# A change to a kernel

A Trainium2 kernel in Tile for eight cores. Each change is traced through the code before it is run; then its result is given, and at the end why.

## The inputs

From the reference program:

~~~python
D_MODEL = 4096
BATCH = 1
SEQ = 256
DEPTH = 1
CHUNK = 64
Q_BLOCK = 128
RET_HEADS = 8
RET_HEAD_DIM = 256
RET_WIDTH = RET_HEADS * RET_HEAD_DIM
FOX_HEADS = 16
FOX_HEAD_DIM = 128
FOX_WIDTH = FOX_HEADS * FOX_HEAD_DIM
N_BRANCH = 2
ROPE_BASE = 10000.0
LN_EPS = 1e-5
DEEPNORM_ALPHA = (2.0 * DEPTH) ** 0.25
DEEPNORM_BETA = (8.0 * DEPTH) ** -0.25
COL_SIZES = (RET_WIDTH, RET_WIDTH, RET_WIDTH, RET_WIDTH,
             FOX_WIDTH, FOX_WIDTH, FOX_WIDTH, FOX_WIDTH,
             FOX_HEADS, N_BRANCH * D_MODEL)
IN_COLS = 4 * RET_WIDTH + 4 * FOX_WIDTH + FOX_HEADS + N_BRANCH * D_MODEL
kernel_name = "hybrid_retention_fox_gated_deepnorm"
_first_inputs = setup_float32
_narrow_inputs = setup_float32
~~~

The reference program's inputs, by name, type and shape, before any split over the cores:

~~~text
x: bfloat16 [1, 256, 4096]
ln_in_g: bfloat16 [4096]
ln_in_b: bfloat16 [4096]
w_in: bfloat16 [1, 4096, 24592]
b_gate: bfloat16 [1, 8192]
b_forget: bfloat16 [1, 16]
ret_norm_g: bfloat16 [1, 2048]
ret_norm_b: bfloat16 [1, 2048]
w_branch_ret: bfloat16 [1, 2048, 4096]
w_branch_fox: bfloat16 [1, 2048, 4096]
w_out: bfloat16 [1, 4096, 4096]
ln_post_g: bfloat16 [1, 4096]
ln_post_b: bfloat16 [1, 4096]
~~~

## The kernel

This version passes the check below.

~~~python
import math
import numpy as np
import ml_dtypes
import concourse.bass as bass
from concourse import mybir
F32 = mybir.dt.float32
BF16 = mybir.dt.bfloat16
ALU = mybir.AluOpType
ACTF = mybir.ActivationFunctionType
AX = mybir.AxisListType
S = 256
D = 4096
EPS = 1e-5
ALPHA = 2.0 ** 0.25
GROUP = [list(range(8))]
WARM = 9
def input_shard_spec():
    eight = ("core_a", "core_b", "hbm")
    return {
        "b_forget": (None, eight),
        "ret_norm_g": (None, eight),
        "ret_norm_b": (None, eight),
        "w_branch_ret": (None, None, eight),
        "w_branch_fox": (None, None, eight),
        "w_out": (None, None, eight),
        "ln_post_g": (None, eight),
        "ln_post_b": (None, eight),
    }
def _tables():
    half = 128
    inv = (10000.0 ** (-np.arange(half, dtype=np.float32) / half)).astype(np.float32)
    ang = inv[:, None] * np.arange(S, dtype=np.float32)[None, :]
    rope = np.stack([np.cos(ang), np.sin(ang)], axis=1).astype(np.float32)
    h = np.arange(8, dtype=np.float64)
    lg = np.log1p(-(2.0 ** (-5.0 - h)))
    l = np.arange(S)[:, None]
    j = np.arange(S)[None, :]
    ok = (l // 64) <= (j // 64)
    dec = np.exp(lg[:, None, None] * np.abs(l - j)[None]) * ok[None] / 16.0
    dec = dec.reshape(8, 2, 128, S).transpose(0, 2, 1, 3).reshape(8, 128, 2 * S).astype(np.float32)
    p = np.arange(128)
    same = (p[:, None] % 32 == p[None, :] % 32).astype(np.float32) / 4096.0
    dmask = (p[:, None] % 32 == np.arange(32)[None, :]).astype(np.float32) * 0.25
    cf = np.concatenate([same, dmask], axis=1)
    ident = np.eye(128)
    causal = np.where(p[None, :] <= p[:, None], 0.0, -1e30)
    cb = np.concatenate([ident, causal], axis=1).astype(ml_dtypes.bfloat16)
    sel = np.zeros((66, 256), ml_dtypes.bfloat16)
    for i in range(3):
        sel[32 * i, :128] = 1.0
        sel[32 * i + 1, 128:] = 1.0
    return rope, dec, cf, cb, sel
def kernel(tc, ins, outs):
    nc = tc.nc
    out = outs[0]
    rope_np, dec_np, cf_np, cb_np, sel_np = _tables()
    rope_d = nc.inline_tensor(rope_np, name="rope_tab")
    dec_d = nc.inline_tensor(dec_np, name="dec_tab")
    cf_d = nc.inline_tensor(cf_np, name="cf_tab")
    cb_d = nc.inline_tensor(cb_np, name="cb_tab")
    sel_d = nc.inline_tensor(sel_np, name="sel_tab")
    pid_sp = nc.sync.partition_id()
    x = ins["x"][:, :, :].rearrange("b s d -> (b s) d")
    w_in = ins["w_in"][:, :, :].rearrange("l k c -> (l k) c")
    w_in_v = w_in.rearrange("(j p k) c -> j p k c", j=4, p=128, k=8)
    from contextlib import ExitStack
    with ExitStack() as ctx:
        const = ctx.enter_context(tc.tile_pool(name="const", bufs=1))
        wpool = ctx.enter_context(tc.tile_pool(name="wpool", bufs=16))
        tmp = ctx.enter_context(tc.tile_pool(name="tmp", bufs=2))
        xsh = ctx.enter_context(tc.tile_pool(name="xsh", bufs=4))
        big = ctx.enter_context(tc.tile_pool(name="big", bufs=4))
        acc = ctx.enter_context(tc.tile_pool(name="acc", bufs=6, space=bass.MemoryType.PSUM))
        aux = ctx.enter_context(tc.tile_pool(name="aux", bufs=2, space=bass.MemoryType.PSUM))
        E = mybir.EngineType
        ctx.enter_context(tc.manual_schedule(engines={E.PE, E.DVE, E.Activation, E.SP}))
        pool_order = ExitStack()
        pool_order.enter_context(tc.manual_schedule(engines={E.Pool}))
        xin = [xsh.tile([128, 8, 256], BF16, name="xsh", tag="xsh") for j in range(4)]
        gcol_b = [const.tile([128, 4, 8], BF16, name=f"gcol_b{a}") for a in range(2)]
        def load_x(j, engs):
            for g in range(4):
                c0 = j * 1024 + g * 256
                src = x[:, c0:c0 + 256].rearrange("(tb i) c -> i tb c", i=32)
                engs[g % len(engs)].dma_start(out=xin[j][32 * g:32 * g + 32], in_=src)
                if j == 0 and g == 1:
                    nc.scalar.dma_start(out=gcol_b[0][:, 0], in_=gsrc[0][:, 0])
        def load_w(off, j, mul=256, cuts=(0, 8)):
            t = wpool.tile([128, 8, 256], BF16, name="wt", tag="wt")
            for a, b in zip(cuts, cuts[1:]):
                nc.sync.dma_start(out=t[:, a:b], in_=w_in_v[j, :, a:b, bass.ds(pid_sp * mul + off, 256)])
            return t
        QR, KR, VR, GR, QF, KF, VF, GF = [i * 2048 for i in range(8)]
        FL = 16384
        GT = 16400
        zero = tmp.tile([128, 512], BF16, name="zero", tag="cen")
        nc.vector.memset(zero[:], 0.0)
        ones = const.tile([128, 1], F32, name="ones")
        epsc = const.tile([128, 1], F32, name="epsc")
        nc.vector.memset(epsc[:], EPS)
        dummy = const.tile([128, 1], F32, name="dummy")
        gsrc = [ins[nm][:].rearrange("(j p k) -> p j k", j=4, p=128, k=8) for nm in ("ln_in_g", "ln_in_b")]
        onesb = const.tile([128, 128], BF16, name="onesb")
        wt0 = {}
        cf = const.tile([128, 160], F32, name="cf")
        for j in range(4):
            load_x(j, [nc.sync, nc.scalar, nc.scalar, nc.gpsimd] if j == 0 else [nc.sync])
            if j == 0:
                nc.gpsimd.dma_start(out=gcol_b[1][:, 0], in_=gsrc[1][:, 0])
                nc.gpsimd.memset(ones[:], 1.0)
                nc.gpsimd.memset(onesb[:], 1.0)
            if j == 1:
                for a in range(2):
                    nc.sync.dma_start(out=gcol_b[a][:, 1:4], in_=gsrc[a][:, 1:4])
            for b, off in enumerate((QR, KR, VR, GR)):
                wt0[b, j] = load_w(off, j, cuts=(0, 2, 8) if b == 0 else (0, 8))
            if j == 2:
                nc.sync.dma_start(out=cf[:], in_=cf_d[:, :])
        wq = {}
        for nm, off in (("qf", QF), ("kf", KF), ("vf", VF), ("gf", GF)):
            wq[nm] = [None] * 4
        dma = nc.sync.dma_start
        cb = const.tile([128, 256], BF16, name="cb")
        wq["qf"][0] = load_w(QF, 0)
        rope = const.tile([128, 2, 256], F32, name="rope")
        dma(out=rope[:], in_=rope_d[:, :, :])
        wq["qf"][1] = load_w(QF, 1)
        dma(out=cb[:], in_=cb_d[:, :])
        ident = cb[:, 0:128]
        causal = cb[:, 128:256]
        wq["qf"][2] = load_w(QF, 2)
        wq["qf"][3] = load_w(QF, 3)
        dec = const.tile([128, 2, 256], F32, name="dec")
        rn_b = const.tile([128, 2, 2], BF16, name="rn_b")
        wf2 = const.tile([128, 4, 8, 2], BF16, name="wf2")
        for j in range(4):
            dma(out=wf2[:, j], in_=w_in_v[j, :, :, bass.ds(pid_sp * 2 + FL, 2)])
        for j in range(4):
            wq["kf"][j] = load_w(KF, j)
        dma(out=dec[:].rearrange("p a b -> p (a b)"), in_=dec_d[bass.ds(pid_sp, 1), :, :].rearrange("o p c -> (o p) c"))
        for a, nm in enumerate(("ret_norm_g", "ret_norm_b")):
            dma(out=rn_b[:, a], in_=ins[nm][:, :].rearrange("l (h p) -> p (l h)", p=128))
        sel = const.tile([66, 256], BF16, name="sel")
        dma(out=sel[:], in_=sel_d[:, :])
        bf_b = const.tile([2, 1], BF16, name="bf_b")
        dma(out=bf_b[:], in_=ins["b_forget"][:, :].rearrange("l h -> h l"))
        bg_b = const.tile([128, 2, 4], BF16, name="bg_b")
        for j in range(4):
            wq["vf"][j] = load_w(VF, j)
        for a in range(2):
            dma(out=bg_b[:, a], in_=ins["b_gate"][0, bass.ds(pid_sp * 512 + a * 4096, 512)].rearrange("(c p) -> p c", p=128))
        xown = const.tile([128, 4, 256], BF16, name="xown")
        lnin_b2 = const.tile([128, 2, 256], BF16, name="lnin_b2")
        lnp_b2 = const.tile([128, 2, 256], BF16, name="lnp_b2")
        for h in range(2):
            ph = slice(64 * h, 64 * h + 64)
            dma(out=xown[ph], in_=x[:, bass.ds(pid_sp * 512 + h * 256, 256)].rearrange("(u t) c -> t u c", u=4))
            for a in range(2):
                dma(out=lnin_b2[ph, a, :], in_=ins[("ln_in_g", "ln_in_b")[a]][bass.ds(pid_sp * 512 + h * 256, 256)].unsqueeze(0).to_broadcast([64, 256]))
                dma(out=lnp_b2[ph, a, :], in_=ins[("ln_post_g", "ln_post_b")[a]][0:1, h * 256:h * 256 + 256].to_broadcast([64, 256]))
        for j in range(4):
            wq["gf"][j] = load_w(GF, j)
        wg = {}
        for br in range(2):
            for blk in range(2):
                wg[br, blk] = [load_w(GT + br * 4096 + blk * 256, j, mul=512) for j in range(4)]
        wbr = []
        for nm in ("w_branch_ret", "w_branch_fox"):
            v = ins[nm][:, :, :].rearrange("l (q k p) c -> (l q) p k c", q=4, k=4, p=128)
            lst = []
            for q in range(4):
                t = wpool.tile([128, 4, 512], BF16, name="wt", tag="wt")
                dma(out=t[:], in_=v[q])
                lst.append(t)
            wbr.append(lst)
        wo = []
        v = ins["w_out"][:, :, :].rearrange("l (q k p) c -> (l q) p k c", q=8, k=4, p=128)
        for q in range(8):
            t = wpool.tile([128, 4, 512], BF16, name="wt", tag="wt")
            dma(out=t[:], in_=v[q])
            wo.append(t)
        yr_all = big.tile([128, 8, 512], BF16, name="big", tag="big")
        yf_all = big.tile([128, 8, 512], BF16, name="big", tag="big")
        m_all = [big.tile([128, 8, 512], BF16, name="big", tag="big") for hf in range(2)]
        bs_all = [const.tile([128, 2, 8, 6], F32, name=f"bs_all{u}") for u in range(4)]
        cc = ctx.enter_context(tc.collective(replica_groups=GROUP, shared_outs=[yr_all[:], yf_all[:], m_all[0][:], m_all[1][:], *[b[:] for b in bs_all]], sems=15))
        def gather(i, dst, src):
            inc = cc.remote_dma_broadcast_einops(dst, src, remote_sem=cc.sems[i], repeat="R p f -> S p R f")
            cc.wait_inc(cc.sems[i], inc, acquire=[dst])
        warm = aux.tile([128, 512], F32, name="warm", tag="aux")
        for i in range(WARM):
            nc.tensor.matmul(warm[:], lhsT=zero[:, 0:128], rhs=zero[:], start=True, stop=True)
        nc.tensor.matmul(warm[:, 0:256], lhsT=zero[:, 0:128], rhs=zero[:, 0:256], start=True, stop=True)
        nc.scalar.activation(out=dummy[:], in_=epsc[:], func=ACTF.Sqrt)
        gcol = const.tile([128, 32], F32, name="gcol")
        xg = [const.tile([128, 8, 258], BF16, name=f"xg{j}") for j in range(4)]
        st = const.tile([128, 2, 4, 8], F32, name="st")
        nc.vector.tensor_copy(gcol[:, 0:8], gcol_b[0][:, 0])
        for a in (0, 1):
            nc.gpsimd.tensor_copy(xg[0][:, :, 256 + a], gcol_b[a][:, 0, :])
        def prepare(j):
            x32 = xin[j][:].bitcast(F32)
            plan = ("vp", "aa", "vp", "ap") if j == 0 else ("ap", "va", "pa", "pa")
            xts = {}
            def turn(k2):
                xts[k2] = tmp.tile([128, 256], F32, name="xt", tag="xt", bufs=4)
                nc.vector.transpose(out=xts[k2][:].rearrange("p (a b) -> p a b", b=32), in_=x32[:, :, k2:128:4])
            for k2 in range(4):
                if k2 not in xts:
                    turn(k2)
                if j > 0 and k2 == 0:
                    turn(1)
                if j == 1 and k2 == 0:
                    nc.gpsimd.tensor_copy(gcol[:, 8:32], gcol_b[0][:, 1:4].rearrange("p j k -> p (j k)"))
                if j > 0 and k2 == 0:
                    for a in range(2):
                        nc.gpsimd.tensor_copy(xg[j][:, :, 256 + a], gcol_b[a][:, j, :])
                xtb = xts[k2][:].bitcast(BF16).rearrange("p (t two) -> p t two", two=2)
                for par in range(2):
                    kk = k2 * 2 + par
                    g = gcol[:, j * 8 + kk:j * 8 + kk + 1]
                    o = xg[j][:, kk, 0:256]
                    who = plan[k2][par]
                    if who == "a":
                        nc.scalar.activation(out=o, in_=xtb[:, :, par], func=ACTF.Identity, scale=g)
                    else:
                        (nc.vector if who == "v" else nc.gpsimd).tensor_scalar(out=o, in0=xtb[:, :, par], scalar1=g, scalar2=0.0, op0=ALU.mult, op1=ALU.add)
            nc.vector.tensor_reduce(out=st[:, 0, j, :], in_=xin[j][:], axis=AX.X, op=ALU.add)
            for tb in range(8):
                junk = tmp.tile([128, 256], BF16, name="junk", tag="junk")
                nc.scalar.activation(out=junk[:], in_=xin[j][:, tb, :], func=ACTF.Square, accum_out=st[:, 1, j, tb:tb + 1])
        def mm_block(tiles_j, halves=2, hooks={}):
            res = []
            for hf in range(halves):
                ps = acc.tile([128, 258], F32, name="ps", tag="acc")
                res.append(ps)
            for j in range(4):
                for kk in range(8):
                    for hf in range(halves):
                        nc.tensor.matmul(res[hf][:], lhsT=tiles_j[j][:, kk, hf * 128:hf * 128 + 128], rhs=xg[j][:, kk, :], start=(j == 0 and kk == 0), stop=(j == 3 and kk == 7))
                if j in hooks:
                    hooks[j]()
            return res
        dmask = const.tile([128, 32], BF16, name="dmask")
        st2 = const.tile([128, 16], F32, name="st2")
        ps0 = [acc.tile([128, 258], F32, name="ps", tag="acc") for _ in range(6)] + [aux.tile([128, 258], F32, name="ps", tag="aux") for _ in range(2)]
        raw = []
        for j in range(4):
            prepare(j)
            if j == 3:
                nc.vector.tensor_reduce(out=st2[:].rearrange("p (a t) -> p a t", a=2), in_=st[:].rearrange("p a j t -> p a t j"), axis=AX.X, op=ALU.add)
            for b in range(4):
                for kk in range(8):
                    for hf in range(2):
                        if j == 3 and b == 2 and kk == 2 and hf == 0:
                            pst = acc.tile([128, 16], F32, name="pst", tag="acc")
                            nc.tensor.matmul(pst[:], lhsT=cf[:, 0:128], rhs=st2[:], start=True, stop=True)
                        nc.tensor.matmul(ps0[b * 2 + hf][:], lhsT=wt0[b, j][:, kk, hf * 128:hf * 128 + 128], rhs=xg[j][:, kk, :], start=(j == 0 and kk == 0), stop=(j == 3 and kk == 7))
                if j == 3 and b < 2:
                    raw.append(xsh.tile([128, 2, 258], F32, name="xsh", tag="xsh"))
                    for hf in range(2):
                        nc.scalar.copy(raw[b][:, hf, :], ps0[2 * b + hf][:])
        nc.gpsimd.tensor_copy(dmask[:], cf[:, 128:160])
        pool_order.close()
        ms = const.tile([128, 2, 8], F32, name="ms")
        sq = const.tile([128, 8], F32, name="sq")
        spread = tmp.tile([128, 2, 2, 8, 32], BF16, name="spread", tag="cen")
        mhl = const.tile([128, 2, 2, 8], BF16, name="mhl")
        mlo = const.tile([128, 2, 8], F32, name="mlo")
        def spread_of(a):
            nc.vector.tensor_copy(mhl[:, 0, a, :], ms[:, a, :])
            nc.vector.tensor_tensor(out=mlo[:, a, :], in0=ms[:, a, :], in1=mhl[:, 0, a, :], op=ALU.subtract)
            nc.vector.tensor_copy(mhl[:, 1, a, :], mlo[:, a, :])
            nc.vector.tensor_tensor(out=spread[:, :, a], in0=mhl[:, :, a, :].unsqueeze(3).to_broadcast([128, 2, 8, 32]), in1=dmask[:].unsqueeze(1).unsqueeze(1).to_broadcast([128, 2, 8, 32]), op=ALU.mult)
        nc.vector.tensor_scalar(out=ms[:, 0, :], in0=pst[:, 0:8], scalar1=-1.0, scalar2=None, op0=ALU.mult)
        nc.vector.tensor_tensor(out=sq[:], in0=ms[:, 0, :], in1=ms[:, 0, :], op=ALU.mult)
        nc.vector.tensor_tensor(out=sq[:], in0=pst[:, 8:16], in1=sq[:], op=ALU.subtract)
        nc.vector.tensor_scalar(out=sq[:], in0=sq[:], scalar1=0.0, scalar2=None, op0=ALU.max)
        nc.scalar.activation(out=sq[:], in_=sq[:], func=ACTF.Sqrt, bias=epsc[:])
        spread_of(0)
        nc.vector.reciprocal(out=ms[:, 1, :], in_=sq[:])
        spread_of(1)
        bc = const.tile([128, 2, 256], F32, name="bc")
        def broadcast_stats():
            pbc = acc.tile([128, 512], F32, name="pbc", tag="acc")
            for i in range(2):
                nc.tensor.matmul(pbc[:], lhsT=onesb[:], rhs=spread[:, i].rearrange("p a t i -> p (a t i)"), start=(i == 0), stop=(i == 1))
            nc.vector.tensor_copy(bc[:, 0, :], pbc[:, 0:256])
            nc.scalar.copy(bc[:, 1, :], pbc[:, 256:512])
        NMU = bc[:, 0, :]
        RS = bc[:, 1, :]
        def residual():
            col = const.tile([128, 4, 2], F32, name="col")
            for g in range(4):
                pg = slice(32 * g, 32 * g + 32)
                nc.gpsimd.tensor_copy(col[pg], ms[pg].rearrange("p a (u v) -> p u a v", v=2)[:, :, :, g % 2])
            hres = xsh.tile([128, 4, 256], F32, name="xsh", tag="xsh")
            for u in range(4):
                o = hres[:, u, :]
                nc.gpsimd.tensor_scalar(out=o, in0=xown[:, u, :], scalar1=col[:, u, 0:1], scalar2=col[:, u, 1:2], op0=ALU.add, op1=ALU.mult)
                nc.gpsimd.tensor_tensor(out=o, in0=o, in1=lnin_b2[:, 0, :], op=ALU.mult)
                nc.gpsimd.tensor_tensor(out=o, in0=o, in1=lnin_b2[:, 1, :], op=ALU.add)
                nc.gpsimd.tensor_scalar(out=o, in0=o, scalar1=ALPHA, scalar2=0.0, op0=ALU.mult, op1=ALU.add)
            return hres
        def unfold(pss, np_=128):
            gbs, ts, out_ = [], [], []
            for ps in pss:
                gb = tmp.tile([128, 2], F32, name="gb", tag="gb", bufs=6)
                nc.vector.tensor_copy(gb[:np_], ps[:np_, 256:258])
                gbs.append(gb)
            for ps, gb in zip(pss, gbs):
                t = tmp.tile([128, 256], F32, name="t", tag="unf", bufs=3)
                nc.vector.scalar_tensor_tensor(out=t[:np_], in0=NMU[:np_], scalar=gb[:np_, 0:1], in1=ps[:np_, 0:256], op0=ALU.mult, op1=ALU.add)
                ts.append(t)
            for t, gb in zip(ts, gbs):
                t2 = tmp.tile([128, 256], F32, name="t2", tag="unf2", bufs=3)
                nc.vector.tensor_tensor(out=t2[:np_], in0=t[:np_], in1=RS[:np_], op=ALU.mult)
                out_.append((t2, gb))
            return out_
        def biased(pss, names, dt=BF16, pool=const):
            res = []
            for (t2, gb), name in zip(unfold(pss), names):
                o = pool.tile([128, 256], dt, name=name, tag=name)
                nc.scalar.activation(out=o[:], in_=t2[:], func=ACTF.Identity, bias=gb[:, 1:2])
                res.append(o)
            return res
        def silu2(pss, names):
            un = unfold(pss)
            res, parts = [], []
            hbs = []
            for t2, gb in un:
                hb = tmp.tile([128, 1], F32, name="hb", tag="hb")
                nc.vector.tensor_scalar(out=hb[:], in0=gb[:, 1:2], scalar1=0.5, scalar2=None, op0=ALU.mult)
                hbs.append(hb)
            for (t2, gb), hb in zip(un, hbs):
                gg = tmp.tile([128, 256], F32, name="gg", tag="gg")
                nc.scalar.activation(out=gg[:], in_=t2[:], func=ACTF.Identity, bias=gb[:, 1:2])
                th = tmp.tile([128, 256], F32, name="th", tag="th")
                nc.scalar.activation(out=th[:], in_=t2[:], func=ACTF.Tanh, bias=hb[:], scale=0.5)
                parts.append((th, gg))
            def finish():
                for (th, gg), name in zip(parts, names):
                    o = const.tile([128, 256], BF16, name=name)
                    nc.vector.scalar_tensor_tensor(out=o[:], in0=th[:], scalar=1.0, in1=gg[:], op0=ALU.add, op1=ALU.mult)
                    res.append(o)
                return res
            return finish
        def rotate(ab, name):
            a, b = ab
            o = const.tile([128, 2, 256], BF16, name=name)
            C, Sn = rope[:, 0, :], rope[:, 1, :]
            uv = []
            for p, q in ((C, Sn), (Sn, C)):
                u = tmp.tile([128, 256], F32, name="u", tag="rotu")
                v = tmp.tile([128, 256], F32, name="v", tag="rotv")
                nc.gpsimd.tensor_tensor(out=v[:], in0=b[:], in1=q, op=ALU.mult)
                nc.vector.tensor_tensor(out=u[:], in0=a[:], in1=p, op=ALU.mult)
                uv.append((u, v))
            def finish():
                for half, op in enumerate((ALU.subtract, ALU.add)):
                    nc.vector.tensor_tensor(out=o[:, half, :], in0=uv[half][0][:], in1=uv[half][1][:], op=op)
                return o
            return finish
        def rows(vT, o, blk, pool=aux, tag="aux"):
            pt = pool.tile([128, 256], BF16, name="pt", tag=tag)
            for i in range(2):
                nc.tensor.transpose(pt[:, i * 128:i * 128 + 128], vT[i][:, blk * 128:blk * 128 + 128], ident)
            nc.vector.tensor_copy(o[:, blk, :], pt[:])
        psq = mm_block(wq["qf"], hooks={0: broadcast_stats})
        vrT = biased(ps0[4:6], ("vrT0", "vrT1"))
        gfin = silu2(ps0[6:8], ("sgr0", "sgr1"))
        qab = biased([raw[0][:, 0, :], raw[0][:, 1, :]], ("rota", "rotb"), F32, tmp)
        kab = biased([raw[1][:, 0, :], raw[1][:, 1, :]], ("rota", "rotb"), F32, tmp)
        qfin = rotate(qab, "qT")
        qT = qfin()
        kfin = rotate(kab, "kT")
        kT = kfin()
        sgr = gfin()
        wf = const.tile([128, 32, 32], BF16, name="wf")
        nc.gpsimd.memset(wf[:], 0.0)
        ncb = const.tile([128, 256], BF16, name="ncb")
        nc.gpsimd.memset(ncb[:], 0.0)
        nc.gpsimd.tensor_copy(wf[:, :, 0:2], wf2[:].rearrange("p j k h -> p (j k) h"))
        psf4 = acc.tile([128, 258], F32, name="psf4", tag="acc")
        for kt in range(32):
            q = kt % 4
            nc.tensor.matmul(psf4[32 * q:32 * q + 32, :], lhsT=wf[:, kt, :], rhs=xg[kt // 8][:, kt % 8, :], start=(kt < 4), stop=(kt >= 28))
        v_r = const.tile([128, 2, 256], BF16, name="v_r")
        for blk in range(2):
            rows(vrT, v_r, blk)
        psk = mm_block(wq["kf"])
        fpart = tmp.tile([2, 4, 258], F32, name="fpart", tag="cen")
        for q in range(4):
            nc.scalar.activation(out=fpart[:, q, :], in_=psf4[32 * q:32 * q + 2, :], func=ACTF.Copy)
        fs = const.tile([2, 258], F32, name="fs")
        for q in range(2):
            nc.gpsimd.tensor_tensor(out=fpart[:, 2 * q, :], in0=fpart[:, 2 * q, :], in1=fpart[:, 2 * q + 1, :], op=ALU.add)
        nc.gpsimd.tensor_tensor(out=fs[:], in0=fpart[:, 0, :], in1=fpart[:, 2, :], op=ALU.add)
        qfT = biased(psq, ("qfT0", "qfT1"))
        sT = const.tile([128, 2, 256], BF16, name="sT")
        for lb in range(2):
            j0 = lb * 128
            pss = acc.tile([128, 256], F32, name="pss", tag="acc")
            for dh in range(2):
                nc.tensor.matmul(pss[:, j0:256], lhsT=kT[:, dh, lb * 128:lb * 128 + 128], rhs=qT[:, dh, j0:256], start=(dh == 0), stop=(dh == 1))
            nc.vector.tensor_tensor(out=sT[:, lb, j0:256], in0=pss[:, j0:256], in1=dec[:, lb, j0:256], op=ALU.mult)
        psv = mm_block(wq["vf"])
        ((ft2, fgb),) = unfold([fs], 2)
        bff = const.tile([2, 1], F32, name="bff")
        nc.vector.tensor_tensor(out=bff[:], in0=bf_b[:], in1=fgb[0:2, 1:2], op=ALU.add)
        z = tmp.tile([2, 256], F32, name="z", tag="rotu")
        nc.vector.tensor_scalar(out=z[:], in0=ft2[0:2, :], scalar1=bff[:], scalar2=None, op0=ALU.add)
        za = tmp.tile([2, 256], F32, name="za", tag="rotv")
        nc.scalar.activation(out=za[:], in_=z[:], func=ACTF.Abs)
        nc.scalar.activation(out=za[:], in_=za[:], func=ACTF.Exp, scale=-1.0)
        kfT = biased(psk, ("kfT0", "kfT1"))
        nc.vector.tensor_scalar(out=za[:], in0=za[:], scalar1=1.0, scalar2=None, op0=ALU.add)
        nc.scalar.activation(out=za[:], in_=za[:], func=ACTF.Ln)
        rn = const.tile([128, 2, 2], F32, name="rn")
        nc.vector.tensor_scalar(out=rn[:], in0=rn_b[:], scalar1=0.5, scalar2=None, op0=ALU.mult)
        nc.scalar.activation(out=dummy[:], in_=epsc[:], func=ACTF.Sqrt)
        pso = []
        for jb in range(2):
            ps = aux.tile([128, 256], F32, name="pso", tag="aux")
            for lb in range(jb + 1):
                nc.tensor.matmul(ps[:], lhsT=sT[:, lb, jb * 128:jb * 128 + 128], rhs=v_r[:, lb, :], start=(lb == 0), stop=(lb == jb))
            pso.append(ps)
        psgf = mm_block(wq["gf"])
        nc.vector.scalar_tensor_tensor(out=z[:], in0=z[:], scalar=0.0, in1=za[:], op0=ALU.min, op1=ALU.subtract)
        cum = tmp.tile([2, 256], F32, name="cum", tag="rota")
        one2 = tmp.tile([2, 256], F32, name="one2", tag="rotb")
        nc.gpsimd.memset(one2[:], 1.0)
        nc.vector.tensor_tensor_scan(out=cum[:], data0=one2[:], data1=z[:], initial=0.0, op0=ALU.mult, op1=ALU.add)
        yn = const.tile([128, 2, 256], BF16, name="yn")
        mv = tmp.tile([128, 2, 2], F32, name="mv", tag="mv")
        rv = tmp.tile([128, 2], F32, name="rv", tag="rv")
        bsr = [tmp.tile([128, 6], F32, name="bs", tag="bs") for _ in range(2)]
        for jb in range(2):
            nc.vector.bn_stats(out=bsr[jb][:], in_=pso[jb][:])
        for jb in range(2):
            nc.vector.bn_aggr(out=mv[:, jb, :], in_=bsr[jb][:])
        nc.scalar.activation(out=rv[:], in_=mv[:, :, 1], func=ACTF.Sqrt, bias=epsc[:])
        vfT = biased(psv, ("vfT0", "vfT1"))
        nc.vector.reciprocal(out=rv[:], in_=rv[:])
        for jb in range(2):
            nc.vector.tensor_scalar(out=yn[:, jb, :], in0=pso[jb][:], scalar1=mv[:, jb, 0:1], scalar2=rv[:, jb:jb + 1], op0=ALU.subtract, op1=ALU.mult)
        ncum = tmp.tile([2, 256], F32, name="ncum", tag="rotu")
        nc.vector.tensor_scalar(out=ncum[:], in0=cum[:], scalar1=-math.sqrt(128.0), scalar2=None, op0=ALU.mult)
        for i in range(3):
            nc.vector.tensor_copy(ncb[32 * i:32 * i + 2, :], ncum[:])
            if i < 2:
                nc.vector.tensor_tensor(out=ncum[:], in0=ncum[:], in1=ncb[32 * i:32 * i + 2, :], op=ALU.subtract)
        yr = const.tile([128, 2, 256], BF16, name="yr")
        for eh in range(2):
            pt = aux.tile([128, 256], BF16, name="pt", tag="aux")
            for jb in range(2):
                nc.tensor.transpose(pt[:, jb * 128:jb * 128 + 128], yn[:, jb, eh * 128:eh * 128 + 128], ident)
            ya = tmp.tile([128, 256], F32, name="ya", tag="ya")
            nc.vector.tensor_scalar(out=ya[:], in0=pt[:], scalar1=rn[:, 0, eh:eh + 1], scalar2=rn[:, 1, eh:eh + 1], op0=ALU.mult, op1=ALU.add)
            nc.vector.tensor_tensor(out=yr[:, eh, :], in0=ya[:], in1=sgr[eh][:], op=ALU.mult)
        gather(0, yr_all[:], yr[:].rearrange("p a t -> p (a t)"))
        v_f = const.tile([128, 2, 256], BF16, name="v_f")
        for blk in range(2):
            rows(vfT, v_f, blk, acc, "acc")
        sc = 128.0 ** -0.5
        yf = const.tile([128, 2, 256], BF16, name="yf")
        pT = [const.tile([128, 2, 256], BF16, name=f"pT{h}") for h in range(2)]
        bg = const.tile([128, 2, 4], F32, name="bg")
        nc.vector.tensor_copy(bg[:], bg_b[:])
        gate = {}
        gtile = {}
        def logits_mm(h):
            Ls = []
            for qb in range(2):
                n = (qb + 1) * 128
                L = acc.tile([128, 256], F32, name="L", tag="acc")
                nc.tensor.matmul(L[:, 0:n], lhsT=qfT[h][:, qb * 128:qb * 128 + 128], rhs=kfT[h][:, 0:n], start=True, stop=False)
                nc.tensor.matmul(L[:, n - 128:n], lhsT=ident, rhs=causal, start=False, stop=False, skip_group_check=True)
                nc.tensor.matmul(L[:, 0:n], lhsT=sel[:, h * 128:h * 128 + 128], rhs=ncb[0:66, 0:n], start=False, stop=True)
                Ls.append(L)
            return Ls
        def softmax(Ls):
            mx = [tmp.tile([128, 1], F32, name="mx", tag="mx") for _ in range(2)]
            sm = [tmp.tile([128, 1], F32, name="sm", tag="sm") for _ in range(2)]
            rs = [tmp.tile([128, 1], F32, name="rs", tag="rs") for _ in range(2)]
            pe = [tmp.tile([128, 256], F32, name="pe", tag="pe") for _ in range(2)]
            pb = [tmp.tile([128, 256], BF16, name="pb", tag="pb") for _ in range(2)]
            for qb in range(2):
                nc.vector.tensor_reduce(out=mx[qb][:], in_=Ls[qb][:, 0:(qb + 1) * 128], axis=AX.X, op=ALU.max)
            for qb in range(2):
                nc.vector.tensor_scalar(out=mx[qb][:], in0=mx[qb][:], scalar1=-sc, scalar2=None, op0=ALU.mult)
            for qb in range(2):
                n = (qb + 1) * 128
                nc.scalar.activation(out=pe[qb][:, 0:n], in_=Ls[qb][:, 0:n], func=ACTF.Exp, bias=mx[qb][:], scale=sc, accum_out=sm[qb][:])
            for qb in range(2):
                nc.vector.reciprocal(out=rs[qb][:], in_=sm[qb][:])
            for qb in range(2):
                n = (qb + 1) * 128
                nc.vector.tensor_scalar(out=pb[qb][:, 0:n], in0=pe[qb][:, 0:n], scalar1=rs[qb][:], scalar2=0.5, op0=ALU.mult, op1=ALU.mult)
            return pb
        def probs_t(h, pbs):
            for qb in range(2):
                pt = aux.tile([128, 256], BF16, name="pt", tag="aux")
                for kb in range(qb + 1):
                    nc.tensor.transpose(pt[:, kb * 128:kb * 128 + 128], pbs[qb][:, kb * 128:kb * 128 + 128], ident)
                nc.vector.tensor_copy(pT[h][:, 0:qb + 1, qb * 128:qb * 128 + 128], pt[:, 0:(qb + 1) * 128].rearrange("p (k t) -> p k t", t=128))
        def weigh(h):
            pso = aux.tile([128, 256], F32, name="pso2", tag="aux")
            for qb in range(2):
                for kb in range(qb + 1):
                    nc.tensor.matmul(pso[:, qb * 128:qb * 128 + 128], lhsT=v_f[:, kb, h * 128:h * 128 + 128], rhs=pT[h][:, kb, qb * 128:qb * 128 + 128], start=(kb == 0), stop=(kb == qb), skip_group_check=True)
            nc.vector.tensor_tensor(out=yf[:, h, :], in0=pso[:], in1=sgf[h][:], op=ALU.mult)
        def gate_evac(br, blk, psx):
            if br not in gtile:
                gtile[br] = xsh.tile([128, 4, 256], F32, name="xsh", tag="xsh")
            un = unfold(psx)
            hbs = []
            for i in range(2):
                hb = tmp.tile([128, 1], F32, name="hb", tag="hb")
                nc.vector.tensor_scalar(out=hb[:], in0=un[i][1][:, 1:2], scalar1=bg[:, br, blk * 2 + i:blk * 2 + i + 1], scalar2=0.5, op0=ALU.add, op1=ALU.mult)
                hbs.append(hb)
            for i in range(2):
                c = blk * 2 + i
                gate[br, c] = gtile[br][:, c, :]
                nc.scalar.activation(out=gate[br, c], in_=un[i][0][:], func=ACTF.Tanh, bias=hbs[i][:], scale=0.5)
        ps00 = mm_block(wg[0, 0])
        sgf = silu2(psgf, ("sgf0", "sgf1"))()
        hres = residual()
        L0 = logits_mm(0)
        gate_evac(0, 0, ps00)
        L1 = logits_mm(1)
        ps01 = mm_block(wg[0, 1])
        pb0 = softmax(L0)
        pb1 = softmax(L1)
        ps10 = mm_block(wg[1, 0], hooks={0: lambda: probs_t(0, pb0), 1: lambda: probs_t(1, pb1), 2: lambda: (weigh(0), weigh(1))})
        gather(1, yf_all[:], yf[:].rearrange("p a t -> p (a t)"))
        gate_evac(0, 1, ps01)
        gate_evac(1, 0, ps10)
        ps11 = mm_block(wg[1, 1])
        ysrc = (yr_all, yf_all)
        for hf in range(2):
            mine = const.tile([128, 4, 128], BF16, name=f"mine{hf}")
            def branch(br, c):
                ps = acc.tile([128, 128], F32, name="pbr", tag="acc")
                for kt in range(16):
                    R, a = kt // 2, kt % 2
                    nc.tensor.matmul(ps[:], lhsT=wbr[br][kt // 4][:, kt % 4, c * 128:c * 128 + 128], rhs=ysrc[br][:, R, a * 256 + hf * 128:a * 256 + hf * 128 + 128], start=(kt == 0), stop=(kt == 15))
                return ps
            order = [(0, 0), (0, 1), (0, 2), (0, 3), (1, 0), (1, 1), (1, 2), (1, 3)] if hf == 0 else [(br, c) for c in range(4) for br in range(2)]
            held = {}
            for br, c in order:
                held[br, c] = branch(br, c)
                if hf == 0 and (br, c) == (0, 0):
                    gate_evac(1, 1, ps11)
                if br == 0:
                    continue
                ma = tmp.tile([128, 128], F32, name="ma", tag="ma")
                mb = tmp.tile([128, 128], F32, name="mb", tag="mb")
                nc.vector.scalar_tensor_tensor(out=ma[:], in0=gate[0, c][:, hf * 128:hf * 128 + 128], scalar=1.0, in1=held[0, c][:], op0=ALU.add, op1=ALU.mult)
                nc.vector.scalar_tensor_tensor(out=mb[:], in0=gate[1, c][:, hf * 128:hf * 128 + 128], scalar=1.0, in1=held[1, c][:], op0=ALU.add, op1=ALU.mult)
                nc.vector.tensor_tensor(out=mine[:, c, :], in0=ma[:], in1=mb[:], op=ALU.add)
            gather(2 + hf, m_all[hf][:], mine[:].rearrange("p a t -> p (a t)"))
        land = [t[:].rearrange("p r f -> p (r f)")[:, 2048 * i:2048 * i + 2048].rearrange("p (r f) -> p r f", r=8) for t in (yr_all, yf_all) for i in range(2)]
        nc.scalar.activation(out=dummy[:], in_=epsc[:], func=ACTF.Sqrt)
        rr = xsh.tile([128, 4, 256], F32, name="xsh", tag="xsh")
        def share_stats(u, bs):
            sem = cc.sems[4 + u]
            inc = cc.remote_dma_broadcast_einops(bs_all[u][:, 0], bs[:], remote_sem=sem, repeat="R p f -> S p R f")
            for h in range(2):
                inc += cc.remote_dma_broadcast_einops(bs_all[u][64 - 64 * h:128 - 64 * h, 1], bs[64 * h:64 * h + 64], remote_sem=sem, repeat="R p f -> S p R f")
            cc.wait_inc(sem, inc, acquire=[bs_all[u][:]])
        with tc.manual_schedule(engines={E.Pool}):
            for u in range(4):
                r = rr[:, u, :]
                for g in range(2):
                    ps = acc.tile([128, 128], F32, name="po", tag="acc")
                    for kt in range(32):
                        R, c = kt // 4, kt % 4
                        k0 = c * 128 + 64 * (u % 2)
                        for h in range(2):
                            nc.tensor.matmul(ps[64 * h:64 * h + 64, :], lhsT=m_all[u // 2][:, R, k0:k0 + 64], rhs=wo[R][:, c, h * 256 + g * 128:h * 256 + g * 128 + 128], start=(kt == 0), stop=(kt == 31))
                    sl = slice(g * 128, g * 128 + 128)
                    nc.vector.scalar_tensor_tensor(out=r[:, sl], in0=ps[:], scalar=0.5, in1=hres[:, u, sl], op0=ALU.mult, op1=ALU.add)
                bs = const.tile([128, 6], F32, name=f"bsl{u}")
                nc.vector.bn_stats(out=bs[:], in_=r)
                share_stats(u, bs)
                mv = const.tile([128, 2], F32, name=f"mvp{u}")
                nc.vector.bn_aggr(out=mv[:], in_=bs_all[u][:].rearrange("p a r c -> p (a r c)"))
                sd = const.tile([128, 1], F32, name=f"sd{u}")
                nc.scalar.activation(out=sd[:], in_=mv[:, 1:2], func=ACTF.Sqrt, bias=epsc[:])
                cen = tmp.tile([128, 256], F32, name="cen", tag="cen")
                ob = const.tile([128, 256], BF16, name=f"ob{u}")
                nc.vector.scalar_tensor_tensor(out=cen[:], in0=r, scalar=mv[:, 0:1], in1=lnp_b2[:, 0, :], op0=ALU.subtract, op1=ALU.mult)
                nc.vector.reciprocal(out=sd[:], in_=sd[:])
                nc.vector.scalar_tensor_tensor(out=ob[:], in0=cen[:], scalar=sd[:], in1=lnp_b2[:, 1, :], op0=ALU.mult, op1=ALU.add)
                if u < 1:
                    gather(8 + u, land[u], ob[:])
                else:
                    for h in range(2):
                        gather(7 + 2 * u + h, land[u][64 * h:64 * h + 64], ob[64 * h:64 * h + 64])
                with tc.If(pid_sp == 0):
                    for h in range(2):
                        nc.sync.dma_start(out=out[0, 64 * u:64 * u + 64, :].rearrange("t (r c) -> t r c", c=512)[:, :, 256 * h:256 * h + 256], in_=land[u][64 * h:64 * h + 64])
~~~

## The check

Each version is built for the chip and then run in the instruction-level simulator with its race detector on. The run must end, and the outputs must be finite and agree with the reference within bounds. A version can fail by a data race, a semaphore race, a deadlock, NaN or inf, wrong values, a read of memory that it has not written, or a refusal by the build. The simulator fills memory that was never written with NaN and refuses most reads of bytes that still belong to an earlier tile. Tile gives a tile its slot at its first write; tiles of one tag take their slots in the order in which the code first writes them, while other ready work may be reordered; a deadlock over slots is found when the kernel is built. The race detector takes semaphore waits and drains, with what follows from them, as order. Queue order serves between TensorE's matmuls and transposes, except in the row-tile case below; on another engine it does not order a compute instruction's write after an earlier compute instruction's read, whatever the distance. It also counts as data races, when nothing orders them, two engines on one PSUM bank and 32-partition quadrant, reads included; two matmuls from different row tiles of one tiling mode into one bank and quadrant; and two Pool instructions in which different Q7 cores both read or both write the same 16 partitions, the cores being counted from each operand's start partition. A wait on an engine's compute instruction covers its earlier compute instructions. Most reads of SBUF or PSUM bytes last written under another tensor's name are refused, padding included.

## Change 1, to the kernel above

~~~diff
--- before.py
+++ after.py
@@ -17,7 +17,6 @@
 def input_shard_spec():
     eight = ("core_a", "core_b", "hbm")
     return {
-        "b_forget": (None, eight),
         "ret_norm_g": (None, eight),
         "ret_norm_b": (None, eight),
         "w_branch_ret": (None, None, eight),
@@ -40,15 +39,16 @@
     dec = dec.reshape(8, 2, 128, S).transpose(0, 2, 1, 3).reshape(8, 128, 2 * S).astype(np.float32)
     p = np.arange(128)
     same = (p[:, None] % 32 == p[None, :] % 32).astype(np.float32) / 4096.0
-    dmask = (p[:, None] % 32 == np.arange(32)[None, :]).astype(np.float32) * 0.25
+    dmask = (p[:, None] % 32 == np.arange(32)[None, :]).astype(np.float32)
     cf = np.concatenate([same, dmask], axis=1)
     ident = np.eye(128)
     causal = np.where(p[None, :] <= p[:, None], 0.0, -1e30)
     cb = np.concatenate([ident, causal], axis=1).astype(ml_dtypes.bfloat16)
-    sel = np.zeros((66, 256), ml_dtypes.bfloat16)
-    for i in range(3):
-        sel[32 * i, :128] = 1.0
-        sel[32 * i + 1, 128:] = 1.0
+    sel = np.zeros((8, 80, 256), ml_dtypes.bfloat16)
+    for r in range(8):
+        for i in range(3):
+            sel[r, 32 * i + 2 * r, :128] = 1.0
+            sel[r, 32 * i + 2 * r + 1, 128:] = 1.0
     return rope, dec, cf, cb, sel
 def kernel(tc, ins, outs):
     nc = tc.nc
@@ -60,6 +60,7 @@
     cb_d = nc.inline_tensor(cb_np, name="cb_tab")
     sel_d = nc.inline_tensor(sel_np, name="sel_tab")
     pid_sp = nc.sync.partition_id()
+    pid_pool = nc.gpsimd.partition_id()
     x = ins["x"][:, :, :].rearrange("b s d -> (b s) d")
     w_in = ins["w_in"][:, :, :].rearrange("l k c -> (l k) c")
     w_in_v = w_in.rearrange("(j p k) c -> j p k c", j=4, p=128, k=8)
@@ -100,7 +101,7 @@
         nc.vector.memset(epsc[:], EPS)
         dummy = const.tile([128, 1], F32, name="dummy")
         gsrc = [ins[nm][:].rearrange("(j p k) -> p j k", j=4, p=128, k=8) for nm in ("ln_in_g", "ln_in_b")]
-        onesb = const.tile([128, 128], BF16, name="onesb")
+        onesb = const.tile([64, 128], BF16, name="onesb")
         wt0 = {}
         cf = const.tile([128, 160], F32, name="cf")
         for j in range(4):
@@ -132,17 +133,16 @@
         wq["qf"][3] = load_w(QF, 3)
         dec = const.tile([128, 2, 256], F32, name="dec")
         rn_b = const.tile([128, 2, 2], BF16, name="rn_b")
-        wf2 = const.tile([128, 4, 8, 2], BF16, name="wf2")
-        for j in range(4):
-            dma(out=wf2[:, j], in_=w_in_v[j, :, :, bass.ds(pid_sp * 2 + FL, 2)])
+        wf = const.tile([128, 4, 16], BF16, name="wf")
+        dma(out=wf[:], in_=w_in_v[:, :, bass.ds(pid_sp, 1), FL:FL + 16].rearrange("j p o c -> p j (o c)"))
         for j in range(4):
             wq["kf"][j] = load_w(KF, j)
         dma(out=dec[:].rearrange("p a b -> p (a b)"), in_=dec_d[bass.ds(pid_sp, 1), :, :].rearrange("o p c -> (o p) c"))
         for a, nm in enumerate(("ret_norm_g", "ret_norm_b")):
             dma(out=rn_b[:, a], in_=ins[nm][:, :].rearrange("l (h p) -> p (l h)", p=128))
-        sel = const.tile([66, 256], BF16, name="sel")
-        dma(out=sel[:], in_=sel_d[:, :])
-        bf_b = const.tile([2, 1], BF16, name="bf_b")
+        sel = const.tile([80, 256], BF16, name="sel")
+        dma(out=sel[:], in_=sel_d[bass.ds(pid_sp, 1), :, :].rearrange("o p c -> (o p) c"))
+        bf_b = const.tile([16, 1], BF16, name="bf_b")
         dma(out=bf_b[:], in_=ins["b_forget"][:, :].rearrange("l h -> h l"))
         bg_b = const.tile([128, 2, 4], BF16, name="bg_b")
         for j in range(4):
@@ -183,7 +183,7 @@
         yf_all = big.tile([128, 8, 512], BF16, name="big", tag="big")
         m_all = [big.tile([128, 8, 512], BF16, name="big", tag="big") for hf in range(2)]
         bs_all = [const.tile([128, 2, 8, 6], F32, name=f"bs_all{u}") for u in range(4)]
-        cc = ctx.enter_context(tc.collective(replica_groups=GROUP, shared_outs=[yr_all[:], yf_all[:], m_all[0][:], m_all[1][:], *[b[:] for b in bs_all]], sems=15))
+        cc = ctx.enter_context(tc.collective(replica_groups=GROUP, shared_outs=[yr_all[:], yf_all[:], m_all[0][:], m_all[1][:], *[b[:] for b in bs_all]], sems=16))
         def gather(i, dst, src):
             inc = cc.remote_dma_broadcast_einops(dst, src, remote_sem=cc.sems[i], repeat="R p f -> S p R f")
             cc.wait_inc(cc.sems[i], inc, acquire=[dst])
@@ -264,14 +264,12 @@
         pool_order.close()
         ms = const.tile([128, 2, 8], F32, name="ms")
         sq = const.tile([128, 8], F32, name="sq")
-        spread = tmp.tile([128, 2, 2, 8, 32], BF16, name="spread", tag="cen")
-        mhl = const.tile([128, 2, 2, 8], BF16, name="mhl")
-        mlo = const.tile([128, 2, 8], F32, name="mlo")
+        spread = tmp.tile([64, 2, 8, 32], BF16, name="spread", tag="cen")
+        mhl = const.tile([64, 2, 8], BF16, name="mhl")
         def spread_of(a):
-            nc.vector.tensor_copy(mhl[:, 0, a, :], ms[:, a, :])
-            nc.vector.tensor_tensor(out=mlo[:, a, :], in0=ms[:, a, :], in1=mhl[:, 0, a, :], op=ALU.subtract)
-            nc.vector.tensor_copy(mhl[:, 1, a, :], mlo[:, a, :])
-            nc.vector.tensor_tensor(out=spread[:, :, a], in0=mhl[:, :, a, :].unsqueeze(3).to_broadcast([128, 2, 8, 32]), in1=dmask[:].unsqueeze(1).unsqueeze(1).to_broadcast([128, 2, 8, 32]), op=ALU.mult)
+            nc.vector.tensor_copy(mhl[:, a, :], ms[0:64, a, :])
+            nc.vector.tensor_tensor(out=mhl[32:64, a, :], in0=ms[32:64, a, :], in1=mhl[32:64, a, :], op=ALU.subtract)
+            nc.vector.tensor_tensor(out=spread[:, a], in0=mhl[:, a, :].unsqueeze(2).to_broadcast([64, 8, 32]), in1=dmask[0:64].unsqueeze(1).to_broadcast([64, 8, 32]), op=ALU.mult)
         nc.vector.tensor_scalar(out=ms[:, 0, :], in0=pst[:, 0:8], scalar1=-1.0, scalar2=None, op0=ALU.mult)
         nc.vector.tensor_tensor(out=sq[:], in0=ms[:, 0, :], in1=ms[:, 0, :], op=ALU.mult)
         nc.vector.tensor_tensor(out=sq[:], in0=pst[:, 8:16], in1=sq[:], op=ALU.subtract)
@@ -283,8 +281,7 @@
         bc = const.tile([128, 2, 256], F32, name="bc")
         def broadcast_stats():
             pbc = acc.tile([128, 512], F32, name="pbc", tag="acc")
-            for i in range(2):
-                nc.tensor.matmul(pbc[:], lhsT=onesb[:], rhs=spread[:, i].rearrange("p a t i -> p (a t i)"), start=(i == 0), stop=(i == 1))
+            nc.tensor.matmul(pbc[:], lhsT=onesb[:], rhs=spread[:].rearrange("p a t i -> p (a t i)"), start=True, stop=True)
             nc.vector.tensor_copy(bc[:, 0, :], pbc[:, 0:256])
             nc.scalar.copy(bc[:, 1, :], pbc[:, 256:512])
         NMU = bc[:, 0, :]
@@ -376,27 +373,34 @@
         kfin = rotate(kab, "kT")
         kT = kfin()
         sgr = gfin()
-        wf = const.tile([128, 32, 32], BF16, name="wf")
-        nc.gpsimd.memset(wf[:], 0.0)
         ncb = const.tile([128, 256], BF16, name="ncb")
         nc.gpsimd.memset(ncb[:], 0.0)
-        nc.gpsimd.tensor_copy(wf[:, :, 0:2], wf2[:].rearrange("p j k h -> p (j k) h"))
+        xs = tmp.tile([128, 4, 258], BF16, name="xs", tag="ya")
+        for j in range(4):
+            nc.gpsimd.tensor_copy(xs[:, j, :], xg[j][:, bass.ds(pid_pool, 1), :].rearrange("p o n -> p (o n)"))
         psf4 = acc.tile([128, 258], F32, name="psf4", tag="acc")
-        for kt in range(32):
-            q = kt % 4
-            nc.tensor.matmul(psf4[32 * q:32 * q + 32, :], lhsT=wf[:, kt, :], rhs=xg[kt // 8][:, kt % 8, :], start=(kt < 4), stop=(kt >= 28))
+        for j in range(4):
+            nc.tensor.matmul(psf4[32 * j:32 * j + 16, :], lhsT=wf[:, j, :], rhs=xs[:, j, :], start=True, stop=True)
         v_r = const.tile([128, 2, 256], BF16, name="v_r")
         for blk in range(2):
             rows(vrT, v_r, blk)
         psk = mm_block(wq["kf"])
-        fpart = tmp.tile([2, 4, 258], F32, name="fpart", tag="cen")
+        fpart = tmp.tile([16, 4, 258], F32, name="fpart", tag="cen")
         for q in range(4):
-            nc.scalar.activation(out=fpart[:, q, :], in_=psf4[32 * q:32 * q + 2, :], func=ACTF.Copy)
-        fs = const.tile([2, 258], F32, name="fs")
+            nc.scalar.activation(out=fpart[:, q, :], in_=psf4[32 * q:32 * q + 16, :], func=ACTF.Copy)
+        fs = const.tile([16, 258], F32, name="fs")
         for q in range(2):
             nc.gpsimd.tensor_tensor(out=fpart[:, 2 * q, :], in0=fpart[:, 2 * q, :], in1=fpart[:, 2 * q + 1, :], op=ALU.add)
         nc.gpsimd.tensor_tensor(out=fs[:], in0=fpart[:, 0, :], in1=fpart[:, 2, :], op=ALU.add)
         qfT = biased(psq, ("qfT0", "qfT1"))
+        ((ft, fgb),) = unfold([fs], 16)
+        fz = const.tile([16, 256], F32, name="fz")
+        nc.vector.tensor_scalar(out=fz[:], in0=ft[0:16, :], scalar1=fgb[0:16, 1:2], scalar2=None, op0=ALU.add)
+        fr = m_all[0][0:16]
+        gather(15, fr, fz[:].bitcast(BF16))
+        fr = fr.rearrange("p r f -> p (r f)").bitcast(F32).rearrange("p (r f) -> p r f", r=8)
+        for n in (4, 2, 1):
+            nc.gpsimd.tensor_tensor(out=fr[:, 0:n, :], in0=fr[:, 0:n, :], in1=fr[:, n:2 * n, :], op=ALU.add)
         sT = const.tile([128, 2, 256], BF16, name="sT")
         for lb in range(2):
             j0 = lb * 128
@@ -405,20 +409,9 @@
                 nc.tensor.matmul(pss[:, j0:256], lhsT=kT[:, dh, lb * 128:lb * 128 + 128], rhs=qT[:, dh, j0:256], start=(dh == 0), stop=(dh == 1))
             nc.vector.tensor_tensor(out=sT[:, lb, j0:256], in0=pss[:, j0:256], in1=dec[:, lb, j0:256], op=ALU.mult)
         psv = mm_block(wq["vf"])
-        ((ft2, fgb),) = unfold([fs], 2)
-        bff = const.tile([2, 1], F32, name="bff")
-        nc.vector.tensor_tensor(out=bff[:], in0=bf_b[:], in1=fgb[0:2, 1:2], op=ALU.add)
-        z = tmp.tile([2, 256], F32, name="z", tag="rotu")
-        nc.vector.tensor_scalar(out=z[:], in0=ft2[0:2, :], scalar1=bff[:], scalar2=None, op0=ALU.add)
-        za = tmp.tile([2, 256], F32, name="za", tag="rotv")
-        nc.scalar.activation(out=za[:], in_=z[:], func=ACTF.Abs)
-        nc.scalar.activation(out=za[:], in_=za[:], func=ACTF.Exp, scale=-1.0)
         kfT = biased(psk, ("kfT0", "kfT1"))
-        nc.vector.tensor_scalar(out=za[:], in0=za[:], scalar1=1.0, scalar2=None, op0=ALU.add)
-        nc.scalar.activation(out=za[:], in_=za[:], func=ACTF.Ln)
         rn = const.tile([128, 2, 2], F32, name="rn")
         nc.vector.tensor_scalar(out=rn[:], in0=rn_b[:], scalar1=0.5, scalar2=None, op0=ALU.mult)
-        nc.scalar.activation(out=dummy[:], in_=epsc[:], func=ACTF.Sqrt)
         pso = []
         for jb in range(2):
             ps = aux.tile([128, 256], F32, name="pso", tag="aux")
@@ -426,11 +419,13 @@
                 nc.tensor.matmul(ps[:], lhsT=sT[:, lb, jb * 128:jb * 128 + 128], rhs=v_r[:, lb, :], start=(lb == 0), stop=(lb == jb))
             pso.append(ps)
         psgf = mm_block(wq["gf"])
-        nc.vector.scalar_tensor_tensor(out=z[:], in0=z[:], scalar=0.0, in1=za[:], op0=ALU.min, op1=ALU.subtract)
-        cum = tmp.tile([2, 256], F32, name="cum", tag="rota")
-        one2 = tmp.tile([2, 256], F32, name="one2", tag="rotb")
-        nc.gpsimd.memset(one2[:], 1.0)
-        nc.vector.tensor_tensor_scan(out=cum[:], data0=one2[:], data1=z[:], initial=0.0, op0=ALU.mult, op1=ALU.add)
+        z = tmp.tile([16, 256], F32, name="z", tag="rotu")
+        nc.vector.tensor_scalar(out=z[:], in0=fr[:, 0, :], scalar1=bf_b[:], scalar2=None, op0=ALU.add)
+        za = tmp.tile([16, 256], F32, name="za", tag="rotv")
+        nc.scalar.activation(out=za[:], in_=z[:], func=ACTF.Abs)
+        nc.scalar.activation(out=za[:], in_=za[:], func=ACTF.Exp, scale=-1.0)
+        nc.vector.tensor_scalar(out=za[:], in0=za[:], scalar1=1.0, scalar2=None, op0=ALU.add)
+        nc.scalar.activation(out=za[:], in_=za[:], func=ACTF.Ln)
         yn = const.tile([128, 2, 256], BF16, name="yn")
         mv = tmp.tile([128, 2, 2], F32, name="mv", tag="mv")
         rv = tmp.tile([128, 2], F32, name="rv", tag="rv")
@@ -440,16 +435,21 @@
         for jb in range(2):
             nc.vector.bn_aggr(out=mv[:, jb, :], in_=bsr[jb][:])
         nc.scalar.activation(out=rv[:], in_=mv[:, :, 1], func=ACTF.Sqrt, bias=epsc[:])
+        nc.vector.scalar_tensor_tensor(out=z[:], in0=z[:], scalar=0.0, in1=za[:], op0=ALU.min, op1=ALU.subtract)
+        cum = tmp.tile([16, 256], F32, name="cum", tag="rota")
+        one2 = tmp.tile([16, 256], F32, name="one2", tag="rotb")
+        nc.gpsimd.memset(one2[:], 1.0)
+        nc.vector.tensor_tensor_scan(out=cum[:], data0=one2[:], data1=z[:], initial=0.0, op0=ALU.mult, op1=ALU.add)
         vfT = biased(psv, ("vfT0", "vfT1"))
         nc.vector.reciprocal(out=rv[:], in_=rv[:])
         for jb in range(2):
             nc.vector.tensor_scalar(out=yn[:, jb, :], in0=pso[jb][:], scalar1=mv[:, jb, 0:1], scalar2=rv[:, jb:jb + 1], op0=ALU.subtract, op1=ALU.mult)
-        ncum = tmp.tile([2, 256], F32, name="ncum", tag="rotu")
+        ncum = tmp.tile([16, 256], F32, name="ncum", tag="rotu")
         nc.vector.tensor_scalar(out=ncum[:], in0=cum[:], scalar1=-math.sqrt(128.0), scalar2=None, op0=ALU.mult)
         for i in range(3):
-            nc.vector.tensor_copy(ncb[32 * i:32 * i + 2, :], ncum[:])
+            nc.vector.tensor_copy(ncb[32 * i:32 * i + 16, :], ncum[:])
             if i < 2:
-                nc.vector.tensor_tensor(out=ncum[:], in0=ncum[:], in1=ncb[32 * i:32 * i + 2, :], op=ALU.subtract)
+                nc.vector.tensor_tensor(out=ncum[:], in0=ncum[:], in1=ncb[32 * i:32 * i + 16, :], op=ALU.subtract)
         yr = const.tile([128, 2, 256], BF16, name="yr")
         for eh in range(2):
             pt = aux.tile([128, 256], BF16, name="pt", tag="aux")
@@ -476,7 +476,7 @@
                 L = acc.tile([128, 256], F32, name="L", tag="acc")
                 nc.tensor.matmul(L[:, 0:n], lhsT=qfT[h][:, qb * 128:qb * 128 + 128], rhs=kfT[h][:, 0:n], start=True, stop=False)
                 nc.tensor.matmul(L[:, n - 128:n], lhsT=ident, rhs=causal, start=False, stop=False, skip_group_check=True)
-                nc.tensor.matmul(L[:, 0:n], lhsT=sel[:, h * 128:h * 128 + 128], rhs=ncb[0:66, 0:n], start=False, stop=True)
+                nc.tensor.matmul(L[:, 0:n], lhsT=sel[:, h * 128:h * 128 + 128], rhs=ncb[0:80, 0:n], start=False, stop=True)
                 Ls.append(L)
             return Ls
         def softmax(Ls):
~~~

### Trace

1. The diff, in order.
   - Spec: `b_forget` loses its shard.
   - Tables: `dmask` loses the factor 0.25; `sel` becomes [8, 80, 256].
   - `pid_pool` is new; `onesb` shrinks to 64 partitions.
   - `wf2` and its four DMAs become `wf` [128,4,16] with one DMA; `sel` loads row `pid_sp`; `bf_b` is [16,1].
   - Semaphores go from 15 to 16.
   - `spread` and `mhl` take 64 partitions, `mlo` goes, and `broadcast_stats` has one matmul.
   - `xs` (tmp tag "ya") is copied on Pool; `psf4` gets four matmuls; `fpart` and `fs` have 16 rows.
   - `fz` is gathered on semaphore 15 into `m_all[0][0:16]`, and Pool sums it.
   - The chain `z`, `za`, `cum`, `ncum` has 16 rows and moves later; one dummy Sqrt goes; `ncb` is read on 80 rows.

2. Statistics. `same` depends only on p mod 32, so `pst` and `ms` repeat every 32 partitions. `nc.vector.tensor_copy(mhl[:, a, :], ms[0:64, a, :])` puts the bf16 high part in rows 0-63. The subtraction then overwrites rows 32-63 with the low part. With `dmask` 1.0, column (t,i) of `spread` is nonzero in rows i and 32+i only, so the ones matmul gives high + low once. Formerly four copies were weighted 0.25 each. The values agree.

3. Legality there. The subtraction's SBUF inputs both start at partition 32; the multiply's both start at 0, so the different-quadrant hazard does not arise. The subtraction is in place over an identical pattern. The one matmul has K=64, sets `start=True` and covers the bank, and no second row tile of its mode writes that bank. Does anything read rows 64-127 of `spread` or `onesb`? The only reader is that matmul, over 64 rows. Closed.

4. Forget weights. `w_in_v` row (j,p,k) is 1024j+8p+k. `wf[p,j,c]` holds k=pid and all 16 heads. `xs[:, j, :]` copies `xg[j]` at kk=pid, the row index that the other matmuls pair with `w_in_v`. On core 0, j=0 covers rows 8p; on core 3, j=2 covers 2048+8p+3; on core 7, j=3 ends at 3072+1016+7=4095. Eight cores times four j cover all 4096 rows once. The group `(o c)` has o=1, so its stride never counts in addressing; whether the builder merges it is not printed.

5. `xs` access. The register belongs to gpsimd, the engine that uses it. Tag "ya" has two slots: `xs`, then the two `ya` tiles. The second `ya` reuses the slot of `xs` after the four matmuls, which PE runs long before. No cycle follows.

6. `psf4`. Each matmul writes partitions 32j to 32j+15 with `start=True`, at a column tile of its own. The old code padded to 32 columns; is 16 a fault? The zero region is the quadrant, so one start does not disturb another. The reads take exactly `32 * q:32 * q + 16`, so unwritten rows 16-31 are never read. The Trainium skill's PSUM page permits column tiles of one bank on disjoint partitions. Closed.

7. Linearity. Columns 256 and 257 hold the slice's sums of w*g and w*b. `unfold([fs], 16)` computes (ps + NMU*gb0)*RS, and `fz` adds gb1. Each term is linear in the partial sums, so adding eight `fz` gives the full projection; the bias enters once, at `z`.

8. Gather layout. `fz[:].bitcast(BF16)` is [16,512]; the destination is [16,8,512]. Regrouped and bitcast it is [16,2048] F32, then [16,8,256] with core R at r=R. The trips n=4, 2, 1 add 4-7 to 0-3, 2-3 to 0-1 and 1 to 0. All bytes lie on partitions 0-15, one Q7 core, with input and output on identical patterns. They are read under `m_all[0]`'s name, after `wait_inc` with `acquire=[dst]`.

9. Semaphores. Used are 0, 1, 2, 3; 4-7 in `share_stats`; 8; then 7+2u+h for u=1..3, which is 9 to 14. Number 15 is unused elsewhere and fits `sems=16`. No increment is shared.

10. Can a peer's gather 2 overwrite `m_all[0]` while this core still reads `fr`? The peer's `mine` needs `branch(1, c)`, which reads from every core's slot of `yf_all` after semaphore 1. That needs this core's `yf`, which follows softmax, then `logits_mm`, then `ncb`, `ncum`, `cum`, `z`. `z` reads `fr[:, 0, :]` after the last Pool add, and a wait on that add covers the earlier ones. Every link is a semaphore wait or a covered earlier instruction. This core's own waited semaphore 15 likewise puts gather 15's writes before gather 2's. Ordered.

11. Deadlock. Of data, the send needs `fz` only, which needs `fpart`, Pool adds and `bc`. DVE first waits for the gather at `z`, after its work for `fz`, `sT` and `kfT`; ACT first waits at `Abs`. PE reaches `psgf` without `z`. The send never needs a peer's data. Tag rotu sees u, u, u, u, z, ncum on two slots; all `u` are consumed by `kfin`. rota and rotb gain only `cum` and `one2`, after the rotations. The removed dummy Sqrt carried no wait.

12. `z` uses a bf16 `scalar1` beside F32 data. The Trainium skill's VectorE page says a [P,1] operand is read at its own dtype and converted. Legal.

13. Selection. Core r's `sel` has ones at rows 32i+2r and 32i+2r+1, the last 64+15=79. `ncb` rows 32i to 32i+15 hold the three bf16 terms; the rest are memset to zero. `ncb[0:80]` is wholly written. The scan runs per partition, so 16 heads do not mix.

14. SBUF bytes per partition. wpool 16*4096=65536; big 32768; xsh 16384. tmp: cen 8256, xt 4096, junk 1024, gb 192, unf and unf2 6144, hb 64, six F32 pairs (gg, th and the four rot tags) 12288, mv/rv/bs 192, ya 2*2080=4160, mx/sm/rs 192, pe 2048, pb 1024, ma and mb 2048: 41728. const comes to about 54848, with `xg` 16512 and `fz` 1024. The sum is 211264 against about 212,800, so about 1,500 remain. The change adds about 960: +2112 for ya and +1024 for `fz`, less 2048 for `wf`/`wf2` and 128 for `mlo`, `bff` and `mhl`. It fits, narrowly; any hidden builder allocation is not printed.

15. Weighing. No step ends in a failure. The riskiest access is the early use of `m_all[0]`, closed by the dependence of `mine` on `yf_all` under semaphore 1. What remains open is builder behaviour: the `(o c)` grouping, the register-indexed Pool read and the thin space margin. The forecast is that the version passes.

Verdict before the run: it passes the check (chance of passing: 77 in 100).

### Result

The version produced NaN or inf.

~~~text
concourse.bass_interp.WorkerFailure: Worker process crashed during simulation: 2 (exit code 1), 8 (exit code 1)
Worker 2 raised bass_rust.NonfiniteError: fz_1074 has 16 nan elements, 0.1953125%
(The other workers' errors are in this exception's `raised`, and on stderr.)
~~~

## Trying a fix

Worker 2's line names `fz`: 16 NaN elements, 0.1953125%, hence 8192 elements. `fz` has 16*256 = 4096 F32 values; only the sent view `fz[:].bitcast(BF16)` has 16*512 = 8192. Each F32 word's low half is mantissa bits. Read as BF16, about one such half in 256 has an all-ones exponent: about 16 of 4096. So the values are likely finite and the change's send under a false dtype is the fault; worker 8's text is not shown, likely the same. A repair can send whole F32 words. The destination then takes that dtype too: `m_all[0][0:16].bitcast(F32)` is [16,8,256] over the same bytes, with no new buffer where space is short. The other printed gathers send true dtypes; `x32` joins finite BF16 pairs, whose upper element supplies the exponent.

~~~diff
--- before.py
+++ after.py
@@ -397,7 +397,6 @@
         fz = const.tile([16, 256], F32, name="fz")
         nc.vector.tensor_scalar(out=fz[:], in0=ft[0:16, :], scalar1=fgb[0:16, 1:2], scalar2=None, op0=ALU.add)
-        fr = m_all[0][0:16]
-        gather(15, fr, fz[:].bitcast(BF16))
-        fr = fr.rearrange("p r f -> p (r f)").bitcast(F32).rearrange("p (r f) -> p r f", r=8)
+        fr = m_all[0][0:16].bitcast(F32)
+        gather(15, fr, fz[:])
         for n in (4, 2, 1):
             nc.gpsimd.tensor_tensor(out=fr[:, 0:n, :], in0=fr[:, 0:n, :], in1=fr[:, n:2 * n, :], op=ALU.add)
~~~

Source and destination now both name F32, so the finite test sees the 4096 values themselves, and the Pool adds read the same 8192 bytes per partition as before. Counts, semaphores and space stay the same. The new risk is a remote destination that is a bitcast view of a shared BF16 tile, which no printed line tries. A race on the early use of `m_all[0]` may also have been hidden. Both seem less likely than a pass. Chance of passing: 76 in 100.

The patched version passed the check.

The run confirms that the F32 view of `m_all[0][0:16]` is accepted as a remote destination, and that the values of `fz` are finite. The same words reach the same bytes and no arithmetic changes, so the patch only quiets the check; it gives up no part of the change. The patched version was not run on a chip.

## Why change 1 failed

The rule is that the simulator's finite check reads a sent tile in the dtype of the view that names it; the message's element count shows this. Before the change each gather and `share_stats` sent its tile under the tile's own dtype. Nothing printed shows a cast in the new gather on semaphore 15: it is a plain push of bytes. The failing version on a chip was not run; there the bytes would move unchanged, and only the checker objects.

The trace in hindsight. Step 8 went wrong. It noted "`fz[:].bitcast(BF16)` is [16,512]", checked shape, regrouping and core order, and closed. It assumed that a view with another dtype is harmless in a transfer, without asking what the simulator's finite check would read through it. The F32 source, the BF16 view on the sending operand and the check's demand for finite values were all printed.

Step 15 listed grouping, the Pool register read and space as the open points, and missed this one; the patched version passed with all three unchanged.

To carry over. When a change sends or reads F32 data through a BF16 view under a checker that refuses NaN, ask what the low half-words look like in that dtype; viewing finite BF16 pairs as F32 is safe, the reverse is not.
